# A change to a kernel

A Trainium2 kernel in raw Bass. Each change is traced through the code before it is run; then its result is given, and at the end why.

## The inputs

From the reference program:

~~~python
D_MODEL = 1024
BATCH = 1
SEQ = 256
DEPTH = 2
N_A_LAYERS = DEPTH // 2
N_B_LAYERS = DEPTH - N_A_LAYERS
PLE_DIM = 256
SSM_DIM = D_MODEL
SSM_GROUP_DIM = 16
SSM_GROUPS = SSM_DIM // SSM_GROUP_DIM
SSM_STATE = 64
SSM_CHUNK = 128
N_HEADS = 8
HEAD_DIM = 64
Q_BLOCK = 128
REL_BUCKETS = 32
REL_MAX_EXACT = REL_BUCKETS // 2
REL_MAX_DIST = 128
D_FF = 2816
CONV_WIDTH = 3
NEG_INF = -1e30
EPS = 1e-6
A_HEADS = 8
A_KV_HEADS = 2
A_WIDTH = A_HEADS * HEAD_DIM
A_KV_WIDTH = A_KV_HEADS * HEAD_DIM
IDX_HEADS = 4
IDX_DIM = 64
IDX_SCALE = (IDX_HEADS * IDX_DIM) ** -0.5
TOPK_MAX = 256
POOL_WINDOWS = (2, 4, 8, 16)
POOL_GROUP = 128
POOL_WIDTH = POOL_GROUP * len(POOL_WINDOWS)
EVEN_MIX_WIDTH = A_WIDTH + POOL_WIDTH
EVEN_IN_COLS = A_WIDTH + 2 * A_KV_WIDTH + IDX_HEADS * IDX_DIM + IDX_DIM + IDX_HEADS + POOL_WIDTH
C_HEADS = 16
C_WIDTH = C_HEADS * HEAD_DIM
D_FF_2 = -(-8 * D_MODEL // (3 * 256)) * 256
N_EVEN = (DEPTH + 1) // 2
N_ODD = DEPTH // 2
def setup_inputs(seed=0):
    out = dict(first_inputs(seed))
    for name, value in second_inputs(seed + 1).items():
        if name != "x":
            out[name + "_2"] = value
    return out
def setup_inputs(seed=0):
    import zlib
    import numpy as np
    out = dict(_drawn_inputs(seed))
    spreads = {}
    factors = {'ssm_norm': 3.835,
     'ssm_lambda_re': 8.0,
     'lambda_q1': 3.418,
     'lambda_k1': 4.62,
     'lambda_q2': 2.94,
     'lambda_k2': 4.326,
     'ple_norm': 3.691,
     'ev_q_norm_g_2': 8.0,
     'ev_k_norm_g_2': 8.0}
    for name, (base, spread) in spreads.items():
        noise = np.random.default_rng([zlib.crc32(name.encode()), seed]).standard_normal(out[name].shape)
        drawn = base * np.exp(spread * noise) if base else spread * noise
        out[name] = __import__('jax').numpy.asarray(drawn.astype(out[name].dtype))
    for name, factor in factors.items():
        out[name] = (out[name] * factor).astype(out[name].dtype)
    return out
~~~

## The kernel

This version passes the check below. Parts that the changes do not touch are left out, as marked.

~~~python
import math
from contextlib import ExitStack
import numpy as np
import concourse.bass as bass
from concourse import mybir
P = 128
D = 1024
T = 256
KT = D // P
TT = T // P
FF = 2816
STEPS = FF // (2 * P)
# ... lines 13 to 23 left out
RING = 6
# ... lines 25 to 49 left out
MIX = 15264
# ... lines 51 to 63 left out
def normed_at(t):
    return [n for n, i in enumerate(DIFF_NORMED) if 2 * i == t]
# ... lines 66 to 74 left out
class Count:
    def __init__(self, sem):
        self.sem, self.n, self.i, self.per = sem, 0, None, 0
# ... lines 78 to 81 left out
    def leave(self, turns):
        assert self.n - self.base == self.per, (self.n - self.base, self.per)
        self.n, self.i = self.base + self.per * turns, None
class Counts:
# ... lines 86 to 91 left out
    def up(self, ins, name):
        c = self.of(name)
        c.n += 1
        ins.then_inc(c.sem, 1)
    def up_and_wait(self, ins, name):
        self.up(ins, name)
        self.eng.wait_ge(self.of(name).sem, self.of(name).value())
# ... lines 99 to 102 left out
    def wait(self, name, k=1):
        c = self.of(name)
        c.n += k
        self.eng.wait_ge(c.sem, c.value())
# ... lines 107 to 113 left out
def program(nc, a, out):
# ... lines 115 to 117 left out
    with ctx:
        def sb(name, shape, dt=f32):
            return ctx.enter_context(nc.sbuf_tensor(name, shape, dt))
        ring = sb("ring", [P, RING, 2048])
        with nc.sbuf_tensor("s5_work", [P, 2, SPLIT, 2048], f32) as s5_work:
# ... lines 123 to 131 left out
        with nc.sbuf_tensor("mix_r", [P, MIX], f32r) as mix_r:
            pass
        mix = sb("mix", [P, MIX])
        with nc.sbuf_tensor("s5_cm", [P, 2, 2, PAIRS, 32], f32) as s5_cm:
# ... lines 136 to 138 left out
        acc = ctx.enter_context(nc.psum_tensor("acc", [P, 4, 512], f32))
        up = [ctx.enter_context(nc.psum_tensor(f"up{i}", [P, 2, T], f32)) for i in range(2)]
# ... lines 141 to 150 left out
        def sem(name):
            if name not in sems:
                sems[name] = ctx.enter_context(nc.semaphore(name))
            return sems[name]
        ring_full = [sem(f"ring_full{i}") for i in range(RING)]
        DMAS = ["par", "x", "s5_par", "s5_mat", "s5_c", "s5_t", "pe0", "pe1", "bias_oh", "bias_w",
                "bias_r", "halves", "causal", "stickmask", "outd"]
        dma = {n: sem(f"dma_{n}") for n in DMAS}
        def carve(*sizes):
            at, views = 0, []
            for shape in sizes:
                n = int(np.prod(shape))
                v = mix[:, at:at + n]
# ... lines 164 to 168 left out
                at += n
            assert at <= MIX, at
            return views
        (s_cs, s_sn, s_in, s_k0, s_y, s_tmat, s_prep, s_small, s_r) = carve(
            (PAIRS, P), (PAIRS, P), (2, 2, KT * P), (KT, P), (2, T), (P,), (3, PAIRS), (20, PAIRS), (4, P))
        def batches(v):
            return v.rearrange("p (n k a t) -> p n k a t", n=2, k=2, t=P)
        s_z, s_m = batches(s5_work[:, 0, 2]), batches(s5_work[:, 1, 2])
        s_pc, s_ps = batches(s5_work[:, 0, 0]), batches(s5_work[:, 1, 0])
        def flat(v):
            return v.rearrange("p a b -> p (a b)")
        def halves(v, n=32):
            return v.rearrange("p (k a b) -> p k a b", k=2, b=n)
        s_craw, s_cn = halves(flat(s_cs)[:, 2048:4096]), halves(flat(s_sn)[:, 2048:3072], GDIM)
        s_t0, s_t1 = halves(flat(s_sn)[:, 3072:4096], GDIM), halves(s5_work[:, 0, 1, 0:1024], GDIM)
        s_bt, s_bn = halves(ring[:, 5]), halves(s5_work[:, 0, 1, 1024:2048], GDIM)
        ssm_x = s5_work[:, 1, 1].rearrange("p (k t) -> p k t", k=KT)
        s_ab = s_in[:, 0].rearrange("p k (a b) -> p k a b", b=32)
        def own(v, h):
            return v[STATE * h:STATE * h + STATE], slice(GDIM * h, GDIM * h + GDIM)
        def batch_order(v):
            return v.rearrange("p (m q i) -> p m i q", m=4, i=2)
        def pair_order(v):
            return v.rearrange("p (m i q) -> p m i q", m=4, i=2)
        (f_u, f_c, f_gg, f_h, f_pe) = carve((4, 258), (4, T), (2, T), (2, T), (4, T))
        gate_ps, val_ps, h_ps = side[:, 0, 0:T], side[:, 1, 0:T], side[:, 1, T:2 * T]
        (d_k, d_q, d_v, d_bias, d_tmp, d_sq, d_l, d_a, d_at, d_st, d_half) = carve(
# ... lines 196 to 204 stand in the diff
         e_out, e_cnt, e_pw, e_half, e_u, e_pa) = carve(
            (TT, P), (T,), (4, T), (3, T), (3, 2 * T), (2, 2 * T), (2, 2 * T), (2, 2 * T), (4, 2 * T),
            (2, T), (2, T), (TT, 4), (T,), (64,), (8,), (2, T), (4, T), (4, P), (P,),
            (4, 16 + T), (4, 16 + T))
        at = 256 + 256 + 4 * T + 3 * T + 5 * 2 * T
        e_sq_r = mix_r[:, at:at + 4 * T].rearrange("p (a b) -> p a b", a=2)
        at += 2 * 2 * T
        e_half_r = mix_r[:, at:at + P]
        e_pb = e_tmp.rearrange("p a b -> p (a b)")[:, 0:4 * (16 + T)].rearrange("p (a b) -> p a b", a=4)
        (k_k, k_q, k_v, k_mask, k_tri, k_z, k_t, k_b, k_a, k_out) = carve(
            (KT, T), (KT, T), (TT, D), (384,), (P,), (3, 768), (2, 768), (2, 768), (2, 768), (2, T))
        def heads(v):
            return v.rearrange("p (e q) -> p e q", e=2)
        def by_parity(v):
            return v.rearrange("p (j s) -> p s j", s=2)
        def hi(name):
            return opnd[SET[name]][:, 0]
        def lo(name):
            return opnd[SET[name]][:, 1]
        block = ctx.enter_context(nc.Block())
        @block.sync
        def _(sp):
            def load(r, slot):
                sp.dma_start(ring[:, r], a["stream"][slot].rearrange("a p n -> (a p) n")).then_inc(ring_full[r], 16)
            sp.dma_start(par[:], a["par"]).then_inc(dma["par"], 16)
            sp.dma_start(s_in[:, 1], a["s5_b"].rearrange("p r m t -> p r (m t)")).then_inc(dma["s5_mat"], 16)
# ... lines 231 to 237 left out
            def steady(first, turns):
                with sp.Fori(0, turns) as i:
                    for r in range(RING):
                        sp.wait_ge(sem("w_ready"), i * RING + (first - RING + r + 1))
                        load(r, bass.ds(i * RING + (first + r), 1))
            def listed(first, end):
                for s in range(first, end):
# ... lines 245 to 247 left out
            for name in ("kvq", "qkv"):
                first = START[name] // RING * RING
                steady(done, (first - done) // RING)
                done = first + 3 * RING
                listed(first, done)
# ... lines 253 to 260 left out
        def _(pool):
# ... lines 262 to 280 left out
            first = START["glu"] + 2
            c.wait("w_hi_ready", first - START["glu"])
            c.wait("w_ready", first)
            low_part(first)
# ... lines 285 to 287 left out
            def low_parts(first, end):
                cuts = [first] + [s for s in sorted(borders) if first < s < end] + [end]
# ... lines 290 to 293 left out
            def steady(first, end):
                if end - first < 2 * RING:
                    for s in range(first, end):
                        low_part(s)
                    return
                turns = (end - first) // RING
                with pool.Fori(0, turns) as i:
                    c.enter(i, w_hi_ready=RING, w_ready=RING)
                    for k in range(RING):
                        low_part(first, k)
                    c.leave(turns)
                for s in range(first + turns * RING, end):
# ... lines 306 to 309 left out
            for g in range(4):
                wdt = 2 ** g
                c.up_and_wait(nc.gpsimd.tensor_tensor(dst[:, g:, 16:], src[:, g:, 16:], src[:, g:, 16 - wdt:16 + T - wdt],
# ... lines 313 to 322 left out
        def _(act):
# ... lines 324 to 326 left out
            def high_part(s, i=None):
# ... lines 328 to 331 left out
                c.up(A(w_hi[:, s % SPLIT], ring[:, s % RING], ACT.Copy), "w_hi_ready")
# ... lines 333 to 336 left out
            def new_operand(name, squares=True):
                for m in range(KT):
                    c.up(A(hi(name)[:, m], x[:, m], ACT.Copy, scale=gain(name, m)), "hi_ready")
                    if squares:
                        c.up(A(sq[:, m], x[:, m], ACT.Square), "sq_ready")
            def from_psum(name, m, src, buf, scale=1.0):
# ... lines 343 to 345 left out
                c.up_and_wait(A(b, src, ACT.Copy, scale=scale), "act_step")
                c.up(A(hi(name)[:, m], b, ACT.Copy), "hi_ready")
            def rms(tokens=False, folded=True):
                nc.scalar.preload_act_table_set("natural_log_exp_and_others")
                c.wait("ssq")
                if folded:
                    c.up(A(rstd[:], aux[1][:, 0:T], ACT.Copy), "ssq_sb")
                    c.wait("ssq_all")
                c.up_and_wait(A(rstd[:], aux[1][:, 0:T], ACT.Ln, scale=1.0 / ((QUAD if folded else 1) * D), bias=eps),
                              "act_step")
                c.up(A(rstd[:], rstd[:], ACT.Exp, scale=-0.5), "rstd")
                if tokens:
                    c.wait("tok_ps")
                    c.up(A(tok[:, 2:4], aux[0][:, 0:2], ACT.Copy), "rstd_tok")
# ... lines 360 to 371 left out
            def s5_tables(g):
                q = slice(8 * g, 8 * g + 8)
                c.wait("s5_frac")
                c.up_and_wait(A(s_cs[:, q], s_sn[:, q], ACT.Sin, scale=TWO_PI / 2), "s5_sin")
                c.up(A(s_sn[:, q], s_sn[:, q], ACT.Sin, scale=-TWO_PI if g > 1 else TWO_PI), "s5_sin")
                c.up_and_wait(A(s_cs[:, q], s_cs[:, q], ACT.Square), "s5_sin")
                c.up(A(s_cs[:, q], s_cs[:, q], ACT.Copy, scale=-2.0, bias=1.0), "s5_tables")
            def decay(n):
# ... lines 380 to 382 left out
                c.up(A(s_r[:, :, 1:P], src, ACT.Copy), "s5_r")
            def s5_turns(g):
                for q in range(8 * g, 8 * g + 8):
                    c.up(A(s_cs[:, q], s_tmat, ACT.Copy, scale=w[:, 5, q:q + 1]), "s5_u")
                act.wait_ge(sem("s5_u"), c.of("s5_u").value())
                q = slice(8 * g, 8 * g + 8)
                c.up(A(s_sn[:, q], s_cs[:, q], ACT.Copy, bias=ROUND), "s5_round")
            c.wait("s5_bt_ps", 2)
            b_ps = [acc[:, 2 * r:2 * r + 2].rearrange("p a (b c) -> p (a b) c", c=32) for r in range(2)]
            for r in range(2):
                for h in range(2):
                    part, cols = own(b_ps[r], h)
                    c.up(A(own(s_bn, h)[0][:, r], part[:, :, cols], ACT.Copy, scale=1.0 - 2.0 * r), "s5_bn")
            act.wait_ge(dma["x"], 16)
            for m in range(KT):
                c.up(A(ssm_x[:, m], x[:, m], ACT.Copy, scale=gain("ssm", m)), "ssm_ready")
            act.wait_ge(dma["s5_c"], 16)
            for h in range(2):
                part, cols = own(s_craw, h)
                c.up(A(own(s_cn, h)[0], part[:, :, :, cols], ACT.Copy), "s5_cn")
            for r in range(2):
                c.up(A(s_bt[:, r], b_ps[r], ACT.Copy, scale=1.0 - 2.0 * r), "s5_bt")
            for m in range(KT):
                c.up(A(sq[:, m], x[:, m], ACT.Square), "sq_ready")
# ... lines 407 to 411 left out
            for r in range(2):
                c.wait("s5_ab_ps")
                c.up(A(s_in[:, 0, r], acc[:, 2 * r:2 * r + 2].rearrange("p a b -> p (a b)"), ACT.Copy), "s5_ab_sb")
# ... lines 415 to 419 left out
            for q in range(4):
                r = slice(32 * q, 32 * q + 32)
                c.up(A(s_k0[r, :, r], side[r, 0, 0:T].rearrange("p (m c) -> p m c", c=32), ACT.Copy), "k0_sb")
# ... lines 423 to 431 left out
            def s5_act(m):
                c.wait("s5_ysum")
                b = s_y[:, m % 2]
                c.up_and_wait(A(b, b, ACT.Gelu_apprx_tanh), "act_step")
                c.up(A(hi("s5")[:, m], b, ACT.Copy), "hi_ready")
# ... lines 437 to 446 left out
            def operand_tile(name, m):
                c.wait("x_ready")
                c.up(A(hi(name)[:, m], x[:, m], ACT.Copy, scale=gain(name, m)), "hi_ready")
                c.up(A(sq[:, m], x[:, m], ACT.Square), "sq_ready")
# ... lines 451 to 462 left out
            def ffn(l, end):
                S = START[f"ffn{l}"]
                def tile(parity, part):
# ... lines 466 to 468 left out
                    c.up(A(opnd[1][:, 0, 2 * parity + part], h_ps, ACT.Copy), "h_hi")
# ... lines 470 to 494 left out
            def pe_operand(l):
                act.wait_ge(dma[f"pe{l}"], 16)
                for k in range(2):
                    c.up(A(opnd[1][:, 0, 6 + k], f_pe[:, k], ACT.Copy), "pe_hi")
            def ple(l, ends):
                S = START[f"ple{l}"]
                high_parts_to(S + 3)
                rms()
                for g in range(4):
                    c.wait("ple_u")
                    c.up(A(f_c[:, 2 * (g % 2):2 * (g % 2) + 2], f_u[:, 2 * (g % 2):2 * (g % 2) + 2, 2:258],
                           ACT.Sigmoid), "gated")
                    high_parts_to(S + g + 4)
                    for m in (2 * g, 2 * g + 1):
                        operand_tile(ends[0], m)
                for name in ends[1:]:
                    new_operand(name, squares=False)
            def residual(name, S):
                for m in range(KT):
                    high_parts_to(S + m // 2 + (3 if m >= 6 else 2))
                    operand_tile(name, m)
            def head_norms(n, count, raw, sqb, sq_r, first, banks):
                if n < count:
                    if n >= 2:
                        act.wait_ge(sem("qk_ready"), first + n - 1)
                    c.wait("hn_raw")
                    c.up_and_wait(A(sqb[:, n % 2], raw[:, n % 3], ACT.Square), "act_step")
                    if n:
                        act.wait_ge(sem("hn_ssq"), first + n)
                    c.up(A(sq_r[:, 0], sqb[:, n % 2], ACT.Copy), "hn_sq")
                if 1 <= n <= count:
# ... lines 526 to 532 stand in the diff
                nk = P * (n % 2 + 1)
                c.wait("neg_max")
                b = n % 2
                for e in range(2):
                    L = lbuf[:, b].rearrange("p (c k) -> p c k", c=2)[:, e, 0:nk]
                    c.up(A(L, L, ACT.Exp, bias=st[:, 40 + 2 * b + e:41 + 2 * b + e],
                           accum_out=st[:, 44 + 2 * b + e:45 + 2 * b + e]), "exps")
            def attn_copy(n, at, per):
                nk = n % 2 + 1
                c.wait("at_ps")
                src = up[n % 2][:].rearrange("p a t -> p (a t)").rearrange("p (j k q) -> p j k q", j=per, k=4 // per)
                for j in range(per):
                    t = (n // 2) % 2
                    dst = at[:, per * t + j].rearrange("p (k q) -> p k q", k=2)[:, 0:nk, (n % 2) * P:(n % 2) * P + P]
                    c.up(A(dst, src[:, j, 0:nk], ACT.Copy), "at_sb")
            act.dma_start(f_pe[:, 0:2], a["p0"]).then_inc(dma["pe0"], 16)
            pe_operand(0)
            ffn(0, "ple0")
            act.wait_ge(dma["bias_w"], 16)
            act.dma_start(d_bias, a["scratch_toeplitz"]).then_inc(dma["bias_r"], 16)
            ple(0, ["q", "kv"])
            S = START["kvq"]
            high_parts_to(S + 2)
            c.wait("mix_free")
            act.dma_start(d_half, a["halves"]).then_inc(dma["halves"], 16)
            rms(True)
            def diff_square(n):
# ... lines 560 to 572 stand in the diff
            def diff_exps():
                for qb in range(2):
                    c.wait("diff_max")
                    nk = P * (qb + 1)
                    for e in range(2):
                        L = d_l[:, qb].rearrange("p (c k) -> p c k", c=2)[:, e, 0:nk]
                        c.up(A(L, L, ACT.Exp, bias=d_st[:, 40 + 2 * qb + e:41 + 2 * qb + e],
                               accum_out=d_st[:, 44 + 2 * qb + e:45 + 2 * qb + e]), "diff_exps")
            for t in range(2, DIFF_HALVES):
                for h in heads_at(DIFF_AT, t - 3):
                    c.wait("diff_at_ps")
                    if h >= 2:
                        act.wait_ge(sem("diff_pv"), h - 1)
                    c.up(A(d_at[:, h % 2, 0:3 * P], acc[:, 2, 0:3 * P], ACT.Copy), "diff_at_sb")
                for h in heads_at(DIFF_PV, t - 1):
                    c.wait("diff_pv")
                    c.up(A(sq[:, h], aux[h % 2][:, 0:T], ACT.Copy), "o_raw")
                    c.up(A(d_q[:, h], aux[h % 2][:, 0:T], ACT.Square), "o_sq")
                for h in heads_at(DIFF_PV, t - 2):
                    c.wait("o_ssq")
                    c.up_and_wait(A(d_q[:, h], aux[h % 2][:, T:2 * T], ACT.Ln, scale=1.0 / P, bias=eps), "o_ln")
# ... lines 594 to 602 stand in the diff
                    high_parts_to(S + min(t // 2, 12) + 2)
                for h in heads_at(DIFF_AT, t - 1):
                    diff_exps()
                for h in heads_at(DIFF_OUT, t):
                    act.wait_ge(sem("mm_done"), S + 1 + DIFF_ORDER.index("q3"))
                    c.wait("o_norm")
                    c.up(A(hi("diff")[:, h], sq[:, h], ACT.Copy, scale=sub_g), "hi_ready")
            residual("ffn1", START["wo"])
            act.dma_start(f_pe[:, 0:2], a["p1"]).then_inc(dma["pe1"], 16)
            pe_operand(1)
            ffn(1, "ple1")
            ple(1, ["even"])
            S = START["evin"]
            high_parts_to(S + 2)
            c.wait("mix_free")
            act.dma_start(e_half, a["halves"]).then_inc(dma["halves"], 16)
            act.dma_start(e_causal, a["causal"]).then_inc(dma["causal"], 16)
            act.dma_start(e_cnt, a["count"]).then_inc(dma["causal"], 16)
            act.dma_start(e_pw, a["pool_w"]).then_inc(dma["causal"], 16)
            rms(True)
            e_relu = e_at.rearrange("p a b -> p (a b)").rearrange("p (q h k) -> p q h k", q=2, h=4)
            for n in range(3 + 1):
                high_parts_to(S + (3, 5, 6, 8)[n])
                if n in (1, 2):
                    nk = P * n
                    c.wait("idx_ps")
                    c.up(A(e_relu[:, n - 1, :, 0:nk], acc[:, 0:4, 0:nk], ACT.Relu), "idx_relu")
                if n == 0:
                    act.wait_ge(dma["halves"], 32)
                    c.up(A(e_half_r, e_half, ACT.Copy), "half_r")
# ... lines 633 to 643 left out
            for m in range(4):
                c.wait("pool_ps")
                from_psum("mixed", 4 + m, acc[:, m, 0:T], e_out, pcol("pscale", m, 1))
# ... lines 647 to 654 left out
            for t in range(STICK_HALVES):
# ... lines 656 to 664 left out
                if p is not None:
                    c.wait("z_abs")
                    b = k_t[:, p % 2]
                    c.up_and_wait(A(b, b, ACT.Exp, scale=-1.0), "act_step")
# ... lines 669 to 676 left out
        def _(dve):
            c = Counts(dve, sem)
            V = nc.vector
            def step(ins):
                c.up_and_wait(ins, "dve_step")
# ... lines 682 to 689 left out
            def over_rms(dst, u):
                c.up_and_wait(V.tensor_tensor(dst, up[u][:], rstd[:].unsqueeze(1).broadcast_to([P, 2, T]), ALU.mult),
# ... lines 692 to 701 left out
            c.up_and_wait(TTo(w[:, 1], lr, w[:, 0], ALU.mult), "s5_mu")
# ... lines 703 to 720 left out
            def evacuate(s):
# ... lines 722 to 725 left out
                c.up_and_wait(TTo(dst, src, r, ALU.mult), "up_free")
# ... lines 727 to 782 left out
            def s5_products(n):
# ... lines 784 to 789 left out
                bu = acc[:, 2 * b:2 * b + 2].rearrange("p e (i k t) -> p k (e i) t", i=2, k=2)
# ... lines 791 to 852 left out
            for m in range(KT):
# ... lines 854 to 856 left out
                c.up_and_wait(V.tensor_tensor(x[:, m], x[:, m], f_h[:, 0], ALU.add), "x_ready")
                low_tile("ffn0", m)
                if m == 5:
                    c.wait("bias_ps")
                    c.up_and_wait(V.tensor_copy(d_row, aux[0][0:HEADS, 0:384]), "bias_sb")
            def ffn(l, end):
# ... lines 863 to 868 left out
                def tile(s, k, u, i, n, parity, part):
                    dve.wait_ge(sem("mm_done"), s + k + 1 if i is None else i * 6 + (s + k + 1))
                    if conv:
                        over_rms(f_u[:, 0:2, 2:258], u)
                        for t, o in ((0, gate_ps), (1, val_ps)):
# ... lines 874 to 883 left out
                            if t == 0:
                                c.up_and_wait(ins, "g_ready")
# ... lines 886 to 891 left out
                    c.up_and_wait(V.tensor_tensor(h_ps, f_gg[:, 0], val_ps, ALU.mult), "h_raw")
                    hh, hl = opnd[1][:, 0, 2 * parity + part], opnd[1][:, 1, 2 * parity + part]
                    c.wait("h_hi")
                    c.up_and_wait(V.tensor_tensor(hl, h_ps, hh.bitcast(f32), ALU.subtract), "h_ready")
# ... lines 896 to 907 left out
                for m in range(KT):
                    if m % 2 == 0:
                        c.wait("acc_bank") if m < KT - 2 else dve.wait_ge(sem("mm_done"), S + 33)
                    c.up_and_wait(V.tensor_tensor(x[:, m], x[:, m], acc[:, m // 2, (m % 2) * T:(m % 2) * T + T],
# ... lines 912 to 921 left out
            def ple(l, ends):
# ... lines 923 to 925 left out
                for g in range(4):
# ... lines 927 to 931 left out
                    step(V.tensor_tensor(f_c[:, b:b + 2], f_c[:, b:b + 2],
                                         acc[:, g].rearrange("p (a t) -> p a t", a=2), ALU.mult))
                    for e in range(2):
                        m = 2 * g + e
                        c.up_and_wait(V.tensor_tensor(x[:, m], x[:, m], f_c[:, b + e], ALU.add), "x_ready")
                    for e in range(2):
                        low_tile(ends[0], 2 * g + e)
                c.tell("mix_free")
                for name in ends[1:]:
                    for m in range(KT):
                        low_tile(name, m)
            def residual(name, S, u0):
                for g in range(4):
                    dve.wait_ge(sem("mm_done"), S + g + 1)
                    for e in range(2):
                        m = 2 * g + e
                        c.up_and_wait(V.tensor_tensor(x[:, m], x[:, m], up[(u0 + g) % 2][:, e], ALU.add), "x_ready")
                    c.tell("up_free")
                    for e in range(2):
                        low_tile(name, 2 * g + e)
            def values(s, u, dst, n):
                dve.wait_ge(sem("mm_done"), s + 1)
                for t in range(TT):
                    step(V.tensor_scalar(dst[:, t], up[u][:, t, 0:n], tok[:, 2 + t:3 + t], None, ALU.mult))
            def head_raw(n, s, u, tmp):
                dve.wait_ge(sem("mm_done"), s + 1)
# ... lines 958 to 964 stand in the diff
                b = n % 2
                L = lbuf[:, b].rearrange("p (c k) -> p c k", c=2)[:, :, 0:nk]
                c.wait("scores")
                S2 = acc[:, 2 * b:2 * b + 2, 0:nk]
                c.up_and_wait(V.scalar_tensor_tensor(L, S2, HD ** -0.5, bias.unsqueeze(1).broadcast_to([P, 2, nk]),
                                                     ALU.mult, ALU.add), "scores_read")
                c.up(V.tensor_reduce(st[:, 40 + 2 * b:42 + 2 * b], L, AX.X, ALU.max, negate=True), "neg_max")
            def softmax_tail(n, lbuf, abuf, st, diff):
                nk = P * (n % 2 + 1)
                b = n % 2
                L = lbuf[:, b].rearrange("p (c k) -> p c k", c=2)[:, :, 0:nk]
                c.wait("exps", 2)
                if n >= 2:
                    c.wait("at_ps")
                r = st[:, 48 + 2 * b:50 + 2 * b]
                step(V.reciprocal(r, st[:, 44 + 2 * b:46 + 2 * b]))
                if diff:
                    step(V.tensor_scalar(L[:, 1], L[:, 1], r[:, 1:2], neg_lam, ALU.mult, ALU.mult))
                    c.up(V.scalar_tensor_tensor(abuf[:, b, 0:nk], L[:, 0], r[:, 0:1], L[:, 1], ALU.mult, ALU.add),
                         "probs")
                else:
                    ab = abuf[:, b].rearrange("p (c k) -> p c k", c=2)
                    step(V.tensor_scalar(ab[:, 0, 0:nk], L[:, 0], r[:, 0:1], None, ALU.mult))
                    c.up(V.tensor_scalar(ab[:, 1, 0:nk], L[:, 1], r[:, 1:2], None, ALU.mult), "probs")
                dve.wait_ge(sem("probs"), c.of("probs").value())
# ... lines 990 to 994 left out
            def diff_projection(i):
# ... lines 996 to 1002 left out
                else:
                    head_raw(DIFF_NORMED.index(i), S + i, u, d_tmp)
            def diff_normed(n):
# ... lines 1006 to 1009 left out
                c.up_and_wait(V.scalar_tensor_tensor(dst, d_tmp[:, n % 3].rearrange("p (a t) -> p a t", a=2),
                                                     pcol("qk", int(name[0] == "q"), 1),
                                                     d_sq[:, n % 2].rearrange("p (a t) -> p a t", a=2),
                                                     ALU.mult, ALU.mult), "qk_ready")
            def diff_logits(h):
                c.wait("diff_scores")
                for qb in range(2):
                    nk = P * (qb + 1)
                    L = d_l[:, qb].rearrange("p (c k) -> p c k", c=2)[:, :, 0:nk]
                    bias = d_bias[:, h, 0:T] if qb else d_bias[:, h, P:T]
                    c.up_and_wait(V.scalar_tensor_tensor(L, acc[:, 0:2, P * qb:P * qb + nk], HD ** -0.5,
                                                         bias.unsqueeze(1).broadcast_to([P, 2, nk]), ALU.mult, ALU.add),
                                  "diff_read")
                    c.up(V.tensor_reduce(d_st[:, 40 + 2 * qb:42 + 2 * qb], L, AX.X, ALU.max, negate=True), "diff_max")
            def diff_probs(h):
                if h:
                    c.wait("diff_at_ps")
                for qb in range(2):
                    nk = P * (qb + 1)
                    L = d_l[:, qb].rearrange("p (c k) -> p c k", c=2)[:, :, 0:nk]
                    c.wait("diff_exps", 2)
                    r = d_st[:, 48 + 2 * qb:50 + 2 * qb]
                    step(V.reciprocal(r, d_st[:, 44 + 2 * qb:46 + 2 * qb]))
                    step(V.tensor_scalar(L[:, 1], L[:, 1], r[:, 1:2], neg_lam, ALU.mult, ALU.mult))
                    c.up(V.scalar_tensor_tensor(d_a[:, qb, 0:nk], L[:, 0], r[:, 0:1], L[:, 1], ALU.mult, ALU.add),
                         "diff_probs")
                dve.wait_ge(sem("diff_probs"), c.of("diff_probs").value())
            for t in range(2, DIFF_HALVES):
                if t % 2 == 0 and t <= 24:
                    diff_projection(t // 2 - 1)
                for n in stats_at(t - 2):
                    diff_normed(n)
                for h in heads_at(DIFF_AT, t - 1):
                    if h == 0:
                        dve.wait_ge(dma["bias_r"], 16)
# ... lines 1045 to 1052 stand in the diff
                    c.up(V.tensor_tensor(sq[:, h], sq[:, h], d_q[:, h], ALU.mult), "o_norm")
                for h in heads_at(DIFF_OUT, t):
                    dve.wait_ge(sem("o_norm"), h + 1)
                    c.wait("hi_ready")
                    c.up(V.scalar_tensor_tensor(lo("diff")[:, h], sq[:, h], sub_g, hi("diff")[:, h].bitcast(f32),
                                                ALU.mult, ALU.subtract), "lo_ready")
            residual("ffn1", START["wo"], BANK["wo"])
            pe_operand()
            ffn(1, "ple1")
            ple(1, ["even"])
            S, u0 = START["evin"], BANK["evin"]
            c.wait("rstd_tok")
            dve.wait_ge(sem("mm_done"), S + 1)
            for t in range(TT):
                step(V.tensor_scalar(e_v[:, t], up[u0 % 2][:, t, 0:P], tok[:, 2 + t:3 + t], None, ALU.mult))
                step(V.tensor_scalar(e_w[:, t], up[u0 % 2][:, t, P:P + 4], tok[:, 2 + t:3 + t], 1.0 / 16,
                                     ALU.mult, ALU.mult))
            c.tell("up_free")
            c.wait("rstd")
            def even_normed(n):
                c.wait("hn_rstd")
                src = e_tmp[:, n % 3].rearrange("p (a t) -> p a t", a=2)
                bc = e_sq[:, n % 2].rearrange("p (a t) -> p a t", a=2)
                if n == 0:
                    c.up_and_wait(V.scalar_tensor_tensor(e_k, src[:, 0], pcol("evqk", 0, 1), bc[:, 0],
                                                         ALU.mult, ALU.mult), "qk_ready")
                else:
                    c.up_and_wait(V.scalar_tensor_tensor(e_q[:, 2 * n - 2:2 * n], src, pcol("evqk", 1, 1), bc,
# ... lines 1081 to 1104 left out
            def low(n):
                head_low(n, e_sq, e_sq_r)
# ... lines 1107 to 1147 left out
            for t in range(STICK_HALVES):
# ... lines 1149 to 1156 left out
                if p is not None:
                    c.wait("remain")
                    z = heads(k_z[:, p % 3])
                    c.up(V.tensor_tensor(z, z, acc[:, 2:4, 0:384], ALU.subtract), "log_a")
                p = stick_pair(t - 1)
                if p is not None:
# ... lines 1163 to 1165 left out
                    c.up_and_wait(V.scalar_tensor_tensor(heads(k_z[:, p % 3]), acc[:, 0:2, 0:384], HD ** -0.5, mask,
# ... lines 1167 to 1177 left out
        def _(pe):
            c = Counts(pe, sem)
            MM = nc.tensor.matmul
# ... lines 1181 to 1189 left out
            def three(o, l_hi, l_lo, r_hi, r_lo, start, stop):
                MM(o, l_hi, r_hi, start=start, stop=False, skip_group_check=True)
                MM(o, l_lo, r_hi, start=False, stop=False, skip_group_check=True)
                return MM(o, l_hi, r_lo, start=False, stop=stop, skip_group_check=True)
            def square_sums(h):
                c.wait("sq_ready", KT // 2)
                for q in range(4):
                    ins = MM(aux[1][QUAD * q:QUAD * q + QUAD, 0:T], ones[:, 0:QUAD], sq[:, 4 * h + q],
                             start=(h == 0), stop=(h == 1), tile_position=(0, QUAD * q), skip_group_check=True)
                if h:
                    c.up(ins, "ssq")
            def all_sums():
                c.wait("ssq_sb")
                c.up(MM(aux[1][:, 0:T], ones, rstd[:], start=True, stop=True, skip_group_check=True), "ssq_all")
            def token_rstd(norms):
                c.wait("rstd", norms)
                for t in range(TT):
                    ins = MM(aux[0][:, t:t + 1], rstd[:, t * P:(t + 1) * P], ident[:, 0:1],
                             start=(t == 0), stop=(t == TT - 1), skip_group_check=True)
# ... lines 1209 to 1266 left out
            def down_slot(s, ops, first, last, i=None, each=False, added=None):
                slot_ready(s, i)
                b = s % SPLIT
                for m in range(KT):
                    if added is not None and m % 2 == 0:
                        pe.wait_ge(sem("x_ready"), added + m + 2)
                    for k in range(2):
                        w = slice((8 * k + m) * P, (8 * k + m + 1) * P)
                        ins = three(acc[:, m // 2, (m % 2) * T:(m % 2) * T + T], w_hi[:, b, w], w_lo[:, b, w],
                                    opnd[1][:, 0, ops + k], opnd[1][:, 1, ops + k],
                                    first and k == 0 and m % 2 == 0, last and k == 1)
# ... lines 1278 to 1282 left out
            def whole_part(s, o, ks, fresh=False):
                for k in ks:
                    if fresh:
                        c.wait("ssm_ready")
                    for m in range(2):
                        ins = MM(o[:, m], ring[:, s, (2 * k + m) * P:(2 * k + m + 1) * P], ssm_x[:, k],
                                 start=(k == 0 and m == 0), stop=(k == KT - 1), skip_group_check=True)
# ... lines 1290 to 1295 left out
            def s5_transposed(src, name):
                for r in range(2):
                    for m in range(KT):
                        o = acc[:, 2 * r + m // 4, (m % 4) * P:(m % 4) * P + P]
# ... lines 1300 to 1304 left out
            c.up(MM(aux[0][:, T:T + 2], ones, tok[:, 0:2], start=True, stop=True), "lam_sum")
# ... lines 1306 to 1310 left out
            for m in range(KT):
                c.wait("sq_ready")
                ins = MM(aux[1][:, 0:T], ones, sq[:, m], start=(m == 0), stop=(m == KT - 1), skip_group_check=True)
            c.up(ins, "ssq")
            def s5_k0():
                c.wait("lam_exp")
                c.wait("s5_cm", 4)
                for m in range(KT):
                    for r in range(2):
                        for q in range(4):
                            ins = MM(side[32 * q:32 * q + 32, 0, 32 * m:32 * m + 32], s_bt[:, r, 4 * m + q],
                                     s5_cm[:, r, 0, 4 * m + q], start=(r == 0), stop=(r == 1),
                                     tile_position=(0, 32 * q), skip_group_check=True)
                c.up(ins, "k0_ps")
            def s5_in(n):
# ... lines 1326 to 1330 left out
                for s in range(2):
                    for i in range(2):
                        for r in range(2):
                            for e in range(2):
                                q, m = 2 * b + e, 2 * M + i
                                rows = slice(32 * q, 32 * q + 32)
                                at = (2 * i + r) * P
                                ins = MM(acc[:, q, at:at + P], s_in[rows, s, r, m * P:(m + 1) * P],
                                         sq[rows, m, s * P:(s + 1) * P], start=(s == 0 and i == 0 and r == 0),
                                         stop=(s == 1), skip_group_check=True)
                c.up(ins, "s5_bu")
            def s5_out(n):
# ... lines 1343 to 1345 left out
                if b == 0:
                    if M >= 2:
                        c.wait("s5_ysum", 2)
                    for i in range(2):
                        MM(bank(i)[:, 0:P], s_k0[:, 2 * M + i], sq[:, 2 * M + i, 0:P], start=(i == 0), stop=False,
                           skip_group_check=True)
                for k, v in enumerate((s_pc[:, n % 2, 0], s_pc[:, n % 2, 1], s_ps[:, n % 2, 0], s_ps[:, n % 2, 1])):
# ... lines 1353 to 1355 left out
                    for i in range(2):
                        for odd in range(2):
                            for e in range(2):
# ... lines 1359 to 1362 left out
                                ins = MM(o, s5_cm[:, r, 1 - odd, pair], rhs, start=False, stop=(k == 3),
                                         tile_position=(0, 32 * q), skip_group_check=True)
# ... lines 1365 to 1398 left out
            for m in range(1, KT):
                up_slot("s5", S + m)
                if m == 4:
                    pe.wait_ge(dma["bias_oh"], 16)
                    c.up(MM(aux[0][0:HEADS, 0:384], d_oh[:, 384:384 + HEADS], d_oh[:, 0:384], start=True, stop=True),
                         "bias_ps")
            def ffn(l, name):
                S = START[f"ffn{l}"]
                assert used[0] == BANK[f"ffn{l}"]
# ... lines 1408 to 1411 left out
                def down(s, parity, first=False, last=False, i=None, each=False):
                    c.wait("h_ready", 2)
                    ins = down_slot(s, 2 * parity, first, last, i, each)
                    c.up(ins, "mm_done")
                down(S + 4, 0, first=True)
# ... lines 1417 to 1428 left out
            def ple(l):
                S = START[f"ple{l}"]
                assert used[0] == BANK[f"ple{l}"]
# ... lines 1432 to 1436 left out
            def head_stats(n, sq_r, half_r, banks):
                c.wait("hn_sq")
                c.wait("hn_lo")
                if n >= 2:
                    c.wait("hn_ln")
                MM(banks[n % 2], half_r, sq_r[:, 0], start=True, stop=False, skip_group_check=True)
                c.up(MM(banks[n % 2], half_r, sq_r[:, 1], start=False, stop=True, skip_group_check=True), "hn_ssq")
# ... lines 1444 to 1454 left out
            def head_values(h, o, v, at, rows):
                MM(o[:, 0:T], v[:, 0], at[:, 0:T], start=True, stop=False, skip_group_check=True)
                return MM(o[:, P:T], v[:, 1], at[:, T + P:2 * T], start=False, stop=True, skip_group_check=True)
# ... lines 1458 to 1460 left out
            assert used[0] == BANK["kvq"]
            def diff_half(i, half, o):
                b, kind = (S + i) % SPLIT, DIFF_ORDER[i][0]
                name = "q" if kind == "q" else "kv"
                if DIFF_ORDER[i] == "k0" and half == 0:
                    c.wait("hi_ready", KT)
                    c.wait("lo_ready", KT)
                for k in range(4 * half, 4 * half + 4):
                    if i == 0:
                        c.wait("hi_ready")
                        c.wait("lo_ready")
                    for m in range(2):
                        first, last = k == 0 and m == 0, k == KT - 1
                        if kind == "v":
                            w, q = slice(2 * k * P, (2 * k + 2) * P), slice(m * P, (m + 1) * P)
                            ins = three(o[:, m], hi(name)[:, k, q], lo(name)[:, k, q], w_hi[:, b, w], w_lo[:, b, w],
                                        first, last)
                        else:
                            w = slice((2 * k + m) * P, (2 * k + m + 1) * P)
                            ins = three(o[:, m], w_hi[:, b, w], w_lo[:, b, w], hi(name)[:, k], lo(name)[:, k],
                                        first, last)
                    between(k, i == 1, 4 if i == 1 else 0)
                if half:
                    c.up(ins, "mm_done")
                if i == 0:
# ... lines 1486 to 1498 stand in the diff
                    c.wait("diff_read", 2)
                for qb in range(2):
                    for e in range(2):
                        r = slice(HD * e, HD * e + HD)
                        ins = MM(acc[:, e, P * qb:P * qb + P * (qb + 1)], d_q[r, h, qb * P:(qb + 1) * P],
                                 d_k[r, h, 0:P * (qb + 1)], start=True, stop=True, skip_group_check=True)
                c.up(ins, "diff_scores")
            def diff_transposes(h):
                c.wait("diff_probs", 2)
                if h:
                    pe.wait_ge(sem("diff_at_sb"), h)
                for j, (qb, k) in enumerate(((0, 0), (1, 0), (1, 1))):
                    ins = nc.tensor.transpose(acc[:, 2, j * P:(j + 1) * P], d_a[:, qb, k * P:(k + 1) * P], ident)
                c.up(ins, "diff_at_ps")
            def diff_values(h):
                pe.wait_ge(sem("diff_at_sb"), h + 1)
                pe.wait_ge(sem("diff_v"), h // 2 + 1)
                if h == 0:
                    c.wait("rstd_tok")
                if h >= 2:
                    pe.wait_ge(sem("o_ln"), h - 1)
                o, v, at = aux[h % 2], d_v[:, :, h * P:(h + 1) * P], d_at[:, h % 2]
                MM(o[:, 0:T], v[:, 0], at[:, 0:T], start=True, stop=False, skip_group_check=True)
                c.up(MM(o[:, P:T], v[:, 1], at[:, T:T + P], start=False, stop=True, skip_group_check=True), "diff_pv")
            wo = START["wo"]
# ... lines 1524 to 1526 left out
            for t in range(DIFF_HALVES):
# ... lines 1528 to 1540 left out
                for h in heads_at(DIFF_PV, t - 1):
                    c.wait("o_sq")
                    c.up(MM(aux[h % 2][:, T:2 * T], ones, d_q[:, h], start=True, stop=True), "o_ssq")
# ... lines 1544 to 1553 left out
            assert used[0] == BANK["evin"]
# ... lines 1555 to 1558 left out
            c.wait("half_r")
            head_stats(0, e_sq_r, e_half_r, banks)
            def index_scores(qb):
                c.wait("idx_relu" if qb else "idx_ready")
                for h in range(4):
                    r = slice(HD * (h % 2), HD * (h % 2) + HD)
                    ins = MM(acc[:, h, 0:P * (qb + 1)],
# ... lines 1566 to 1580 left out
            def even_scores(n):
# ... lines 1582 to 1584 left out
                for e in range(2):
                    r = slice(HD * e, HD * e + HD)
                    ins = MM(acc[:, 2 * (n % 2) + e, 0:P * (qb + 1)], e_q[r, h, qb * P:(qb + 1) * P],
                             e_k[r, 0:P * (qb + 1)], start=True, stop=True)
                c.up(ins, "scores")
            for n in range(8 + 4):
# ... lines 1591 to 1598 left out
                if n >= 5 and n % 2:
# ... lines 1600 to 1603 left out
                    for e in range(2):
                        v = aux[h % 2][HD * e:HD * e + HD]
                        at = e_at[:, 2 * (h % 2) + e]
                        MM(v[:, 0:T], e_v[:, 0, HD * e:HD * e + HD], at[:, 0:T], start=True, stop=False,
                           tile_position=(0, HD * e), skip_group_check=True)
                        ins = MM(v[:, P:T], e_v[:, 1, HD * e:HD * e + HD], at[:, T + P:2 * T], start=False, stop=True,
                                 tile_position=(0, HD * e), skip_group_check=True)
                    c.up(ins, "pv")
                if n == 9:
                    c.wait("scores_read", 2)
                    c.wait("pooled")
                    for m in range(4):
                        c.up(MM(acc[:, m, 0:T], e_pw[:, m], e_cnt[:, m], start=True, stop=True), "pool_ps")
# ... lines 1617 to 1622 left out
            assert used[0] == BANK["qkv"]
            def stick_half(i, half, o):
                b, token = (S + i) % SPLIT, STICK_ORDER[i][0] == "v"
                for k in range(4 * half, 4 * half + 4):
# ... lines 1627 to 1629 left out
                    for m in range(2):
                        first, last = k == 0 and m == 0, k == KT - 1
                        if token:
                            w = slice(2 * k * P, (2 * k + 2) * P)
                            q = slice(m * P, (m + 1) * P)
                            ins = three(o[:, m], hi("odd")[:, k, q], lo("odd")[:, k, q], w_hi[:, b, w], w_lo[:, b, w],
                                        first, last)
                        else:
                            w = slice((2 * k + m) * P, (2 * k + m + 1) * P)
                            ins = three(o[:, m], w_hi[:, b, w], w_lo[:, b, w], hi("odd")[:, k], lo("odd")[:, k],
                                        first, last)
# ... lines 1641 to 1645 left out
            def stick_logits(p):
# ... lines 1647 to 1649 left out
                for q in range(2):
                    for e in range(2):
                        r = slice(HD * e, HD * e + HD)
                        ins = MM(acc[:, e, q * T:T + q * P], k_k[r, p, q * P:q * P + P], k_q[r, p, q * P:T],
                                 start=True, stop=True, skip_group_check=True)
                c.up(ins, "z_ps")
            def stick_remain(p):
# ... lines 1657 to 1659 left out
                for e in range(2):
                    o, b = acc[:, 2 + e], k_b[:, p % 2, 384 * e:384 * e + 384]
                    MM(o[:, 0:T], k_tri, b[:, 0:T], start=True, stop=False, skip_group_check=True)
                    MM(o[:, P:T], ones, b[:, T:T + P], start=False, stop=False, skip_group_check=True)
                    ins = MM(o[:, T:T + P], k_tri, b[:, T:T + P], start=False, stop=True, skip_group_check=True)
                c.up(ins, "remain")
            def stick_values(p):
# ... lines 1667 to 1670 left out
                for q in range(2):
                    for e in range(2):
                        h, r = 2 * p + e, HD * e
                        ins = MM(aux[p % 2][r:r + HD, q * P:T], k_v[:, q, h * HD:(h + 1) * HD],
                                 k_a[:, p % 2, 384 * e + q * T:384 * e + T + q * P], start=(q == 0), stop=(q == 1),
                                 tile_position=(0, r), skip_group_check=True)
# ... lines 1677 to 1721 left out
def _stream(i):
# ... lines 1723 to 1750 left out
    assert len(s) == N_SLOTS
# ... lines 1752 to 1763 left out
def _layout(i):
# ... lines 1765 to 1802 left out
    a["halves"] = np.kron(np.eye(2), np.ones((HD, HD))).astype(f)
# ... lines 1804 to 1822 left out
~~~

## The check

Each version is built for the chip and then run in the instruction-level simulator with its race detector on. The run must end, and the outputs must be finite and agree with the reference within bounds. A version can fail by a data race, a semaphore race, a deadlock, NaN or inf, wrong values, a read of memory that it has not written, or a refusal by the build. The simulator fills memory that was never written with NaN and refuses most reads of bytes that still belong to an earlier tile.

## Change 1, to the kernel above

~~~diff
--- before.py
+++ after.py
@@ -196,9 +196,6 @@
             (KT, T), (KT, T), (TT, D), (HEADS, T), (3, 2 * T), (2, 2 * T), (2, 2 * T), (2, T),
             (2, 2 * T), (64,), (P,))
         at = KT * T * 2 + TT * D + HEADS * T + 12 * T + 8 * T + 64 + P
-        d_sq_r = mix_r[:, at:at + 4 * T].rearrange("p (a b) -> p a b", a=2)
-        d_half_r = mix_r[:, at + 4 * T:at + 4 * T + P]
-        assert at + 4 * T + P <= MIX
         d_row = d_a.rearrange("p a b -> p (a b)")[0:HEADS, 0:384]
         d_oh = d_sq.rearrange("p a b -> p (a b)")[0:33, 0:384 + HEADS]
         (e_v, e_k, e_q, e_pl, e_tmp, e_sq, e_l, e_a, e_at, e_mask, e_causal, e_w, e_rel, e_st, e_m8,
@@ -526,7 +523,7 @@
                     b = sqb[:, (n - 1) % 2]
                     c.wait("hn_ssq")
                     dve_read = sem("hn_lo")
-                    act.wait_ge(dve_read, first + n)
+                    act.wait_ge(dve_read, n)
                     c.up_and_wait(A(b, banks[(n - 1) % 2], ACT.Ln, scale=1.0 / HD, bias=eps), "hn_ln")
                     c.up(A(b, b, ACT.Exp, scale=-0.5), "hn_rstd")
             def softmax_exp(n, lbuf, st):
@@ -560,13 +557,9 @@
                 if n >= 2:
                     act.wait_ge(sem("qk_ready"), n - 1)
                 c.wait("hn_raw")
-                c.up_and_wait(A(d_sq[:, n % 2], d_tmp[:, n % 3], ACT.Square), "act_step")
-                if n:
-                    act.wait_ge(sem("hn_ssq"), n)
-                c.up(A(d_sq_r[:, 0], d_sq[:, n % 2], ACT.Copy), "hn_sq")
+                c.up(A(d_sq[:, n % 2], d_tmp[:, n % 3], ACT.Square), "hn_sq")
             def diff_root(n):
                 c.wait("hn_ssq")
-                act.wait_ge(sem("hn_lo"), n + 1)
                 b = d_sq[:, n % 2]
                 c.up_and_wait(A(b, acc[:, 3], ACT.Ln, scale=1.0 / HD, bias=eps), "hn_ln")
                 c.up(A(b, b, ACT.Exp, scale=-0.5), "hn_rstd")
@@ -594,9 +587,6 @@
                     c.up(A(d_q[:, h], d_q[:, h], ACT.Exp, scale=-0.5), "o_rstd")
                 for n in stats_at(t - 1):
                     diff_root(n)
-                if t == 2:
-                    act.wait_ge(dma["halves"], 16)
-                    c.up(A(d_half_r, d_half, ACT.Copy), "half_r")
                 for n in normed_at(t - 2):
                     diff_square(n)
                 if t % 2 == 0:
@@ -958,7 +948,7 @@
                 over_rms(tmp[:, n % 3].rearrange("p (a t) -> p a t", a=2), u)
                 c.tell("hn_raw")
             def head_low(n, sqb, sq_r):
-                c.wait("hn_sq")
+                dve.wait_ge(sem("hn_sq"), 8 + n + 1)
                 c.up(V.tensor_tensor(sq_r[:, 1], sqb[:, n % 2], sq_r[:, 0].bitcast(f32), ALU.subtract), "hn_lo")
             def softmax_head(n, lbuf, st, bias):
                 nk = P * (n % 2 + 1)
@@ -1045,8 +1035,6 @@
                     diff_logits(h)
                 for h in heads_at(DIFF_AT, t - 2):
                     diff_probs(h)
-                for n in normed_at(t - 2):
-                    head_low(n, d_sq, d_sq_r)
                 for h in heads_at(DIFF_PV, t - 3):
                     c.wait("o_raw")
                     c.wait("o_rstd")
@@ -1486,13 +1474,11 @@
                     square_sums(half)
             def diff_stats(n):
                 c.wait("hn_sq")
-                c.wait("hn_lo")
                 if n == 0:
-                    c.wait("half_r")
+                    pe.wait_ge(dma["halves"], 16)
                 else:
                     c.wait("hn_ln")
-                MM(acc[:, 3], d_half_r, d_sq_r[:, 0], start=True, stop=False, skip_group_check=True)
-                c.up(MM(acc[:, 3], d_half_r, d_sq_r[:, 1], start=False, stop=True, skip_group_check=True), "hn_ssq")
+                c.up(MM(acc[:, 3], d_half, d_sq[:, n % 2], start=True, stop=True, skip_group_check=True), "hn_ssq")
             def diff_scores(h):
                 pe.wait_ge(sem("qk_ready"), 1 + DIFF_NORMED.index(DIFF_ORDER.index(f"k{h // 2}")))
                 if h:
~~~

### Trace

1. Hunks in order.
   - Views: `d_sq_r`, `d_half_r` and their bound assert go. `d_sq` and `d_half` in `mix` stay.
   - `head_norms`: the act wait on `hn_lo` goes from `first + n` to `n`.
   - `diff_square`: one Square into `d_sq[:, n % 2]` now raises `hn_sq`. The `act_step` wait, the `hn_ssq >= n` wait and the Copy go.
   - `diff_root`: the `hn_lo >= n + 1` wait goes.
   - Act at t == 2: the `halves` wait and the `half_r` increment go.
   - `head_low`: `c.wait("hn_sq")` becomes `wait_ge(sem("hn_sq"), 8 + n + 1)`.
   - DVE diff loop: the `head_low` calls go.
   - `diff_stats`: waits on `hn_lo` and `half_r` go, and a PE wait on `dma["halves"] >= 16` comes. One matmul of `d_half` with `d_sq[:, n % 2]` goes into `acc[:, 3]`.

2. Names and bytes. With T = 256, the tail of the diff carve is 6T + 4T + 4T + 2T + 4T = 20T, plus 64 + 128, which agrees with the `at` formula's `12 * T + 8 * T + 64 + P`. `d_half` is the last P of the carve. The removed views lay after it, so no remaining carve offset moves. `d_half` is written by `act.dma_start(d_half, a["halves"])`, after `c.wait("mix_free")`. Its values are a [128, 128] block of ones and zeros, so it is symmetric and serves as the stationary operand.

3. Operand legality. The stationary operand is f32 [128, 128], the moving one f32 [128, 512], and the output f32 [128, 512], 2 KiB, one bank. The Trainium skill's TensorE page gives a moving maximum of 128×512 for all dtypes, and one bank holds 512 fp32. Plain f32 views of `mix` already feed matmuls in `MM(aux[h % 2][:, T:2 * T], ones, d_q[:, h], ...)`. With `start=True, stop=True` in one instruction the group overwrites the bank and nothing accumulates on it. Both are legal.

4. Is `d_half` landed before PE reads it? For n == 0 PE waits `dma["halves"]` at 16, the full count of the only such DMA issued so far. The second load, `e_half`, is issued by act in the even phase. That follows `ple(1)`, whose `mix_free` from DVE comes after the DVE waits on `mm_done` from ffn1, which PE issues after the diff loop. The second DMA's increments therefore cannot meet this wait. Heads 1 and up follow head 0 in PE's order. The act wait `halves >= 32` keeps its total, since the DMA counts are unchanged.

5. `d_sq` slot by hand.
   - n = 0: act waits `hn_raw` 1, writes slot 0, `hn_sq` = 1. PE waits 1, multiplies, `hn_ssq` = 1. Act's `diff_root(0)` waits that, reads `acc[:, 3]` and overwrites slot 0. Could it overwrite while PE still reads? `hn_ssq` is on the matmul itself and fires at its completion. DVE no longer reads the raw square, so the dropped `hn_lo` wait guarded nothing that is left.
   - n = 1: slot 1, `hn_sq` = 2. PE waits `hn_ln` 1, so the Ln of head 0 has left bank 3 before the new write.
   - n = 2: slot 0 again. `qk_ready >= 1` means `diff_normed(0)` on DVE finished with slot 0. It consumes the `hn_rstd` output of head 0, which follows `hn_ssq` 1, so PE's read is finished as well.
   - n = 7: slot 1, `qk_ready >= 6` covers head 5, the previous owner of slot 1; `hn_ln` 7 covers the Ln of head 6 in the bank.
   The wait lines of `diff_normed` are left out, but its printed operand is that `d_sq` slot and the hunk does not alter it. The removed `hn_ssq >= n` protected the single buffer `d_sq_r`, which is gone.

6. First PE write of `acc[:, 3]` without the `hn_lo` and `half_r` waits. Who used bank 3 earlier? The `ple` multiply on DVE reads `acc[:, g]` for g = 3 through `step`, which waits for it. Later DVE raises `hn_raw`, act waits that, and act's `hn_sq` is what PE waits. The chain still orders DVE's read before the PE write.

7. Act's missing `act_step` wait. The next act instruction to touch slot n % 2 is `diff_root(n)`, behind `hn_ssq`, behind `hn_sq` of this very Square. The read of `d_tmp[:, n % 3]` is likewise complete before head n's `hn_rstd`, before DVE finishes with that slot and refills it for n + 3. Counting is held in `c.n`, so fewer `act_step` increments just give smaller targets on act itself.

8. Even-phase counts. Is 8 the number of diff norms? Projections run for even t from 2 to 24, that is 12 slots of kinds v, k, q. `k{h // 2}` and `q3` show four of each of k and q, and `diff_v` is awaited as `h // 2 + 1`, again four. Twelve less four is 8, though the DIFF_NORMED line itself is left out.
   - DVE `head_low(0)`: `hn_sq >= 9`, the first even Copy. n = 1: 10. The last call keeps the same offset.
   - PE `head_stats(0)`: its own counter stands at 8, so it waits 9 too. Its `hn_lo` counter is 0, so it waits 1, which `head_low(0)` raises.
   - Act `head_norms` call n roots head n − 1 and waits `hn_lo >= n`: call 1 waits 1, raised by `head_low(0)`, the reader of `sqb` slot 0.
   - `half_r`: act now raises it once and PE's even `c.wait` expects 1.
   No counter is left eight too high or too low. The caller's `first` is left out, but it no longer enters the `hn_lo` target.

9. PE's `hn_ln` count in the even phase. `diff_stats` waits 7 of the 8 increments and a `c.wait("hn_ln")` after the diff loop waits the eighth, so `head_stats(2)` waits 9, the Ln of even head 0. Does PE then overwrite `banks[0]` under the Ln of head 0? PE also waits `hn_sq` 11, which act raises in call 2, after call 1 ran that Ln with `c.up_and_wait`. The bank is free by that edge. These counts were not altered.

10. Could the removals create a cycle? At each t act does roots of `stats_at(t - 1)` before the new square. The square previously also depended on `hn_ssq`, and PE on DVE's `head_low`; both edges disappear. The one new edge, the DMA into PE, starts from an act instruction ahead of `rms(True)` that waits only for DVE's `mix_free`. No new cycle arises.

11. Values. Before, the square was split into a rounded part and a remainder and the two products were summed. Now the f32 square is multiplied by exact ones in an f32 matmul, giving the same sum of squares per 64 rows. Ln with scale 1/HD and Exp with −0.5 are untouched.

12. Weighing. No fault was found on the printed lines. The riskiest new access is PE's direct read of `d_sq[:, n % 2]`, which act later rewrites in place; `c.wait("hn_ssq")` in `diff_root` closes it, and `qk_ready >= n - 1` closes the reuse by head n + 2. The remaining risk is in the hidden schedule and the literal 8. The forecast is a pass.

Verdict before the run: it passes the check (chance of passing: 90 in 100).

### Result

The version passed the check. It also gave the right result on a Trainium2 chip.

## Why change 1 passed

A near version failed with a data race:

~~~text
RaceCondition: Single-core race (core 0)
READ(mix) without proper synchronization with prior op WRITE(mix) which is Activation instruction #550, but this READ is only synchronized with Activation instructions through #547.
Prior Instruction I-1931 : ACT Activation wait:S[hn_raw]>=9 out=[dt.float32@mix_set+3840:[[15264, 128], [1, 512]]] in=[dt.float32@mix_set+2304:[[15264, 128], [1, 512]], 0, 1, 0] func=ActivationFunctionType.Square  update:S[act_step]++1
[cut]
~~~

From that version to this one:

~~~diff
--- before.py
+++ after.py
@@ -949,5 +949,5 @@
                 c.tell("hn_raw")
             def head_low(n, sqb, sq_r):
-                c.wait("hn_sq")
+                dve.wait_ge(sem("hn_sq"), 8 + n + 1)
                 c.up(V.tensor_tensor(sq_r[:, 1], sqb[:, n % 2], sq_r[:, 0].bitcast(f32), ALU.subtract), "hn_lo")
             def softmax_head(n, lbuf, st, bias):
~~~

The easiest place to break was the `hn_sq` count that DVE uses in the even phase. `Counts.wait` adds to the waiting engine's own counter (`c.n += k`). Before the change, eight `head_low` calls in the diff loop took DVE's counter to 8, so the first even call waited for 9. The change removes those calls, while act still raises `hn_sq` eight times in `diff_square`. `dve.wait_ge(sem("hn_sq"), 8 + n + 1)` supplies the missing eight.

The near version kept `c.wait("hn_sq")`, so its first even wait asked for 1, which the diff phase had already met. Its message names the unprotected write: a Square waiting on `hn_raw` >= 9, the first even head, reading `mix` at 2304 and writing at 3840. Those are the starts of `e_tmp` and `e_sq`: 256 + 256 + 1024 + 768 = 2304, and 1536 more is 3840. The message does not print the reader; it is likely `head_low`'s subtract, which reads `sqb[:, n % 2]`. With the literal, DVE waits for the Copy that act issues after `c.up_and_wait` on the Square. The rule comes from the code, and the message confirms it.

The trace in hindsight. The forecast was right. Step 8 decided it: 12 projections less four v gives 8, and `hn_sq >= 9` is the first even Copy; `hn_raw>=9` in the message bears out the 8.

A step has false words. Step 10: "The square previously also depended on `hn_ssq`"; in `diff_square` the Square came first, and that wait stood behind it, ahead of the Copy. The cycle argument is unaffected.

Step 5 leans on `diff_normed`'s left-out wait, and step 8 on the left-out DIFF_NORMED line. The pass settles both for the check, and the separate chip run gave the right result. Step 12 named the `d_sq` read as riskiest, while the near version broke at the count that step 8 had closed.

To carry over. When a change removes waits that advance an engine's private semaphore counter but leaves the increments, recompute that engine's later targets on the same semaphore: an old increment may already meet them.
